# A change to a kernel

A Trainium2 kernel in raw Bass. Each change is traced through the code before it is run; then its result is given, and at the end why.

## The inputs

From the reference program:

~~~python
D_MODEL = 1024
BATCH = 1
SEQ = 256
DEPTH = 2
GRID_W = 64
CTX_LEN = 256
HEAD_DIM = 64
N_Q_HEADS = 12
N_KV_HEADS = 4
Q_PER_KV = N_Q_HEADS // N_KV_HEADS
ATTN_WIDTH = N_Q_HEADS * HEAD_DIM
KV_WIDTH = N_KV_HEADS * HEAD_DIM
N_FOURIER_GROUPS = 4
FOURIER_GROUP_DIM = 64
FOURIER_WIDTH = N_FOURIER_GROUPS * FOURIER_GROUP_DIM
MIX_WIDTH = ATTN_WIDTH + FOURIER_WIDTH
EVEN_IN_WIDTH = ATTN_WIDTH + 2 * KV_WIDTH + FOURIER_WIDTH
EVEN_SPLITS = (ATTN_WIDTH, ATTN_WIDTH + KV_WIDTH, ATTN_WIDTH + 2 * KV_WIDTH)
CONV_WIDTH = D_MODEL
CONV_K = 3
D_FF = 2816
N_EXPERTS = 8
TOP_K = 2
D_EXPERT = 3584
Q_BLOCK = 128
ROPE_THETA = 10000.0
ROPE_AXIS_DIM = HEAD_DIM // 2
NORM_EPS = 1e-6
N_EVEN = (DEPTH + 1) // 2
N_ODD = DEPTH // 2
kernel_name = 'hybrid_fourier_gqa_shortconv_moe_dit'
_drawn_inputs = setup_inputs
def setup_inputs(seed: int = 0) -> dict:
    key = jax.random.key(seed)
    ks = jax.random.split(key, 21)
    D = D_MODEL
    f32 = jnp.float32
    return {
        'x': jax.random.normal(ks[0], (BATCH, SEQ, D), f32),
        'c': jax.random.normal(ks[1], (BATCH, D), f32),
        'ctx': jax.random.normal(ks[2], (BATCH, CTX_LEN, D), f32),
        'c_ctx': jax.random.normal(ks[3], (D,), f32),
        'ada_w': _normal(ks[4], (DEPTH, D, 6 * D), D),
        'ada_b': 0.02 * jax.random.normal(ks[5], (DEPTH, 6 * D), f32),
        'norm_w': 1.0 + 0.05 * jax.random.normal(ks[6], (DEPTH, 4, D), f32),
        'e_w_in': _normal(ks[7], (N_EVEN, D, EVEN_IN_WIDTH), D),
        'e_q_gain': 1.0 + 0.05 * jax.random.normal(ks[8], (N_EVEN, HEAD_DIM), f32),
        'e_k_gain': 1.0 + 0.05 * jax.random.normal(ks[9], (N_EVEN, HEAD_DIM), f32),
        'e_w_out': _normal(ks[10], (N_EVEN, MIX_WIDTH, D), MIX_WIDTH),
        'e_ffn_gate': _normal(ks[11], (N_EVEN, D, D_FF), D),
        'e_ffn_up': _normal(ks[12], (N_EVEN, D, D_FF), D),
        'e_ffn_down': _normal(ks[13], (N_EVEN, D_FF, D), D_FF),
        'o_w_in': _normal(ks[14], (N_ODD, D, 3 * CONV_WIDTH), D),
        'o_conv_w': _normal(ks[15], (N_ODD, CONV_K, CONV_WIDTH), CONV_K),
        'o_w_out': _normal(ks[16], (N_ODD, CONV_WIDTH, D), CONV_WIDTH),
        'o_router': _normal(ks[17], (N_ODD, D, N_EXPERTS), D),
        'o_exp_gate': _normal(ks[18], (N_ODD, N_EXPERTS, D, D_EXPERT), D),
        'o_exp_up': _normal(ks[19], (N_ODD, N_EXPERTS, D, D_EXPERT), D),
        'o_exp_down': _normal(ks[20], (N_ODD, N_EXPERTS, D_EXPERT, D), D_EXPERT),
    }
def setup_inputs(seed=0):
    import zlib
    import numpy as np
    out = dict(_drawn_inputs(seed))
    spreads = {}
    factors = {'e_q_gain': 3.7, 'e_k_gain': 2.891}
    for name, (base, spread) in spreads.items():
        noise = np.random.default_rng([zlib.crc32(name.encode()), seed]).standard_normal(out[name].shape)
        drawn = base * np.exp(spread * noise) if base else spread * noise
        out[name] = jnp.asarray(drawn.astype(out[name].dtype))
    for name, factor in factors.items():
        out[name] = (out[name] * factor).astype(out[name].dtype)
    return out
~~~

## The kernel

This version passes the check below. Parts that the changes do not touch are left out, as marked.

~~~python
from contextlib import ExitStack
import numpy as np
import concourse.bass as bass
from concourse import mybir
P = 128
D = 1024
KD = D // P
SEQ = 256
TB = SEQ // P
CTX = 256
NKB = (SEQ + CTX) // P
HD = 64
NQ, NKV = 12, 4
PAIRS = NQ // 2
AW, KW, FW = NQ * HD, NKV * HD, 256
# ... lines 16 to 19 left out
E = 8
DE = 3584
NFE = DE // P
EPS = 1e-6
SCALE = HD ** -0.5
RING = 7
UNIT = 4096
BANK = 512
# ... lines 28 to 41 left out
def stream_order():
    order = [("mod", 0), ("mod", 2), ("win", 0), ("mod", 1), ("mod", 3), ("win", 1), ("win", 2)]
    ada0 = [("ada0", s, h) for s in range(4) for h in range(2)]
    ada1 = [("ada1", s, h) for s in range(6) for h in range(2)]
    order += ada0[:6] + [("wout", j) for j in range(2)] + ada0[6:]
# ... lines 47 to 56 left out
AT = {what: n for n, what in enumerate(ORDER)}
# ... lines 58 to 64 left out
C_ID, C_ONE, C_REV, C_PICK, C_ROWS, C_POW, C_EXP, C_TOK, C_END = 0, 128, 256, 264, 266, 270, 278, 286, 288
EMPTY = 65536.0
LAYOUTS = [(0, 64), (0, 128), (64, 32), (128, 32), (128, 64), (128, 128)]
def build(nc, stream, x_in, ctx_in, vecs, consts, rope, dft, gains, ada_b, norm_w, late, out):
    ctx = ExitStack()
    with ctx:
        def sb(name, shape, dt=F32):
            return ctx.enter_context(nc.sbuf_tensor(name, shape, dt))
        def sem(name):
            return ctx.enter_context(nc.semaphore(name))
        ring = sb("ring", [P, RING, UNIT])
        x = sb("x", [P, TB, D])
        hT = sb("hT", [P, KD, SEQ])
        xn = sb("xn", [P, TB, D])
        aT = sb("aT", [P, NFE * SEQ])
        hTe = sb("hTe", [P, KD, SEQ])
        acc = sb("acc", [P, 6 * D])
        gg = sb("gg", [P, 2, D])
# ... lines 83 to 85 left out
        ab = sb("ab", [P, 5, 2, KD])
# ... lines 87 to 93 left out
        rows_store = nc.dram_tensor("rows_store", (SEQ, D), F32).ap()
        slot_table = nc.dram_tensor("slot_table", (SEQ * E, 2), F32).ap()
        ps = ctx.enter_context(nc.psum_tensor("ps", [P, 8, BANK], F32))
        ident, ones, rev = cst[:, C_ID:C_ID + P], cst[:, C_ONE:C_ONE + P], cst[:, C_REV:C_REV + E]
        pick, pick_rows = cst[:, C_PICK:C_PICK + 2], cst[:, C_ROWS:C_ROWS + 4]
        pow8 = cst[0:1, C_POW:C_POW + E]
# ... lines 100 to 113 stand in the diff
        dftD = aT[:, 5120:5376].rearrange("p (b n) -> p b n", b=2)
        roped = aT[:, 5376:5888]
        rope_t = aT[:, 5888:6400].rearrange("p (w c b n) -> p w c b n", w=2, c=2, b=TB)
        gain_t = aT[:, 6400:6656].rearrange("p (w c n) -> p w c n", w=2, c=2)
        rotated = aT[:, 6656:7168]
        fA = [roped, rotated]
# ... lines 120 to 122 left out
        aT_e = aT[:, :].rearrange("p (u b n) -> p u b n", b=2, n=256)
# ... lines 124 to 126 left out
        y_sum = acc[:, 0:2048].rearrange("p (b d) -> p b d", b=TB)
        y_slot = acc[:, 2048:4096].rearrange("p (b d) -> p b d", b=2)
        empties = aT[:, 5632:5664]
        sel = acc[:, 4096:4608].rearrange("p (b s) -> p b s", b=TB)
        slot_list = acc[:, 4608:4704].rearrange("p (c w) -> p c w", w=2)
        entry = acc[:, 4704:4712].rearrange("p (b j w) -> p b j w", b=TB, w=2)
        selT = acc[:, 5120:5632].rearrange("p (b t) -> p b t", b=2)
        iota, before = acc[:, 5632:5888], acc[:, 5888:6016]
        def small(a, n, w):
            return acc[:, 6016 + a:6016 + a + 2 * n].rearrange("p (b e) -> p b e", b=TB)[:, :, 0:w]
        logit, tmp8, first, second, chosen = (small(16 * i, 8, 8) for i in range(5))
        slot_of = small(80, 8, 8)
        landed = [sem(f"landed{s}") for s in range(RING)]
        used = [sem(f"used{s}") for s in range(RING)]
        small_in, x_in_s, ctx_in_s, tables_in = sem("small_in"), sem("x_in"), sem("ctx_in"), sem("tables_in")
        rows_in, bias_in, late_in = sem("rows_in"), sem("bias_in"), sem("late_in")
        acc_zero, tables_ok, psum_zero, eps_ok = sem("acc_zero"), sem("tables_ok"), sem("psum_zero"), sem("eps_ok")
        silu_ok, mod_sums, mod_ok = sem("silu_ok"), sem("mod_sums"), sem("mod_ok")
        dchain, achain, pchain = sem("dve_chain"), sem("act_chain"), sem("pool_chain")
        root, xn_ok, xT_ok, x_ok = sem("root"), sem("xn_ok"), sem("xT_ok"), sem("x_ok")
        hT_act, hT_dve, raw_act, raw_dve = sem("hT_act"), sem("hT_dve"), sem("raw_act"), sem("raw_dve")
        proj, square, ssum, qk_root = sem("proj"), sem("square"), sem("ssum"), sem("qk_root")
        head_ok, v_ok = sem("head_ok"), sem("v_ok")
        kT_ps, kT_ok, fA_ps, fA_ok, qT_ps, qT_ok, f_ps, f_ok = (
# ... lines 151 to 158 stand in the diff
        logit_ps, exp_in, exp_out, chosen_ok, rank_ps, width_ok = (
            sem(n) for n in ("logit_ps", "exp_in", "exp_out", "chosen_ok", "rank_ps", "width_ok"))
        sel_ok, gather_ps, hTe_act, hTe_dve = (
            sem(n) for n in ("sel_ok", "gather_ps", "hTe_act", "hTe_dve"))
        e_ps, e_silu, e_a, eT_ps, eT_ok, selT_ok, ye_ps, ye_act, ye_dve, comb_ps, comb_ok = (
            sem(n) for n in ("e_ps", "e_silu", "e_a", "eT_ps", "eT_ok", "selT_ok", "ye_ps", "ye_act", "ye_dve",
                             "comb_ps", "comb_ok"))
        table_empty, entries_ok, table_s, rows_out_s, lists_in, token_at_ok, rows_back = (
            sem(n) for n in ("table_empty", "entries_ok", "table_s", "rows_out", "lists_in", "token_at_ok", "rows_back"))
        stored = sem("stored")
# ... lines 169 to 173 left out
        def used_up(ins, what):
            ins.then_inc(used[AT[what] % RING], 1)
# ... lines 176 to 183 left out
        att = sb("att", [P, 3, TB * NQ])
# ... lines 185 to 208 left out
        def _(pool):
            pool.memset(acc[:, 0:4096], 0.0).then_inc(pchain, 1)
            wait_landed(pool, ("mod", 2))
            pool.dma_start(rope_t.rearrange("p w c b n -> p (w c b n)"), rope).then_inc(tables_in, 16)
            pool.dma_start(gain_t.rearrange("p w c n -> p (w c n)"), gains.to_broadcast([P, 256])).then_inc(tables_in, 16)
            pool.wait_ge(pchain, 1)
            pool.dma_start(acc[0:1, 0:4096], ada_b[0:1, 2048:6144]).then_inc(bias_in, 16)
            wait_landed(pool, ("mod", 3))
            pool.dma_start(dftL, dft[:, 0:1024].rearrange("p (b n) -> p b n", b=TB)).then_inc(tables_in, 16)
# ... lines 218 to 225 stand in the diff
            pool.memset(acc[:, :], 0.0).then_inc(pchain, 1)
            pool.wait_ge(pchain, 2)
            pool.dma_start(acc[0:1, :], ada_b[1:2, :]).then_inc(bias_in, 16)
            pool.wait_ge(head_ok, 8)
            pool.memset(empties, EMPTY).then_inc(pchain, 1)
# ... lines 231 to 233 left out
            for i in range(2):
                pool.dma_start(gg[:, i, :], norm_w[4 + 2 * i + 1:4 + 2 * i + 2, :].to_broadcast([P, D])).then_inc(rows_in, 16)
            pool.wait_ge(red_ps, 13)
            pool.dma_start(acc[:, 5632:6016], late).then_inc(late_in, 16)
            pool.wait_ge(xn_ok, 5 * TB)
            pool.dma_start(rows_store.rearrange("(b p) d -> p b d", p=P), xn[:, :, :]).then_inc(rows_out_s, 16)
# ... lines 240 to 257 left out
            for b, o in enumerate((1, 5)):
# ... lines 259 to 262 left out
            def fetch_rows(e):
                pool.wait_ge(gather_ps, 4 * e)
                for b in range(TB):
                    pool.indirect_dma_start(
                        out=xn[:, b, :], out_offset=None, in_=rows_store,
# ... lines 268 to 275 left out
        def _(act):
# ... lines 277 to 289 left out
            for b in range(TB):
                rms(x[:, b, :], xn[:, b, :], pre_stat(0, b), D)
            act.wait_ge(xT_ok, TB)
            for j in range(4):
                act.activation(hT[:, 2 * j:2 * j + 2, :].rearrange("p k t -> p (k t)"), ps[:, j, :],
                               ACT.Copy).then_inc(raw_act, 1)
            def take_mod(n):
                act.wait_ge(mod_rows, n + 1)
                act.activation(mod_part[:, n, :], ps[:, 4 + n % 2, :], ACT.Copy).then_inc(mod_part_ok, 1)
# ... lines 299 to 305 left out
            act.wait_ge(ctx_in_s, 16)
            for b in range(TB):
                rms(ctx_x[:, b, :], acc[:, 4096 + D * b:4096 + D * (b + 1)], pre_stat(1, b), D)
            take_mod(2)
            act.wait_ge(raw_dve, 4)
# ... lines 311 to 316 stand in the diff
                if blk < NKB:
                    dst = k_tok[:, blk, :]
                else:
                    dst = q_tok[:, blk % 2, (0 if blk < 6 else 512):(512 if blk < 6 else 768)]
                act.activation(dst, ps[:, blk, 0:nh * HD], ACT.Square).then_inc(square, 1)
                if blk < NKB:
                    act.activation(v_tok[:, blk, :], ps[:, blk, 256:512], ACT.Copy).then_inc(v_ok, 1)
                elif blk >= 6:
                    act.activation(f_tok[:, blk % 2, :], ps[:, blk, 256:512], ACT.Copy).then_inc(v_ok, 1)
# ... lines 326 to 341 stand in the diff
                    act.wait_ge(probT_ps, m + 1)
                    if m >= 4:
                        act.wait_ge(pv, (m - 4) // 2 + 1)
                    act.activation(probsT[:, m % 4, :], ps[:, 4 + m % 2, :], ACT.Copy).then_inc(probT_ok, 1)
                if n < TB * NQ:
                    act.wait_ge(negmax, n + 1)
                    if n >= 4:
# ... lines 349 to 355 stand in the diff
            def post_pre(post, pre):
                for b in range(TB):
                    act.wait_ge(y_ps, TB * post + b + 1)
                    rms(y_bank(b).rearrange("p a n -> p (a n)"), xn[:, b, :], post_stat(post, b), D)
# ... lines 360 to 365 stand in the diff
                                       scale=ab[:, pre, 0, k:k + 1]).then_inc(hT_act, 1)
            post_pre(0, 2)
            for j in range(NF):
                act.wait_ge(gu_ps, j + 1)
                act.activation(gated[:, j % 4, :], ps[:, j % 4, 0:SEQ], ACT.Silu).then_inc(silu_out, 1)
            post_pre(1, 3)
            for j in range(KD):
# ... lines 373 to 375 left out
                act.activation(conv_c[:, j % 2, :], ps[:, 2 * (j % 2), SEQ:2 * SEQ], ACT.Copy).then_inc(c_out, 1)
            post_pre(2, 4)
# ... lines 378 to 390 left out
            with act.Fori(0, E) as e:
                act.reg_alu(which, widths, 7, ALU.bitwise_and)
                act.reg_alu(widths, widths, 3, ALU.logical_shift_right)
                def take_turned(u):
                    act.wait_ge(eT_ps, e * GU_UNITS + u + 1)
                    act.activation(aT_e[:, u, :, :].rearrange("p b n -> p (b n)"), ps[:, 6 + u % 2, :],
                                   ACT.Copy).then_inc(eT_ok, 1)
# ... lines 398 to 412 left out
                for b in (1, 0):
                    act.wait_ge(ye_ps, e * 4 + 4 - 2 * b)
                    act.activation(y_slot[:, b, 0:BANK], ps[:, 4 + 2 * b, :], ACT.Copy).then_inc(ye_act, 1)
# ... lines 416 to 418 left out
            for b in range(TB):
                act.wait_ge(comb_ok, 4 * E + 2 * b + 2)
                rms(y_sum[:, b, :], xn[:, b, :], post_stat(3, b), D)
# ... lines 422 to 426 left out
        def _(dve):
# ... lines 428 to 441 left out
            for b in range(TB):
                norm_rows(x[:, b, :], xn[:, b, :], pre_stat(0, b))
            dve.wait_ge(small_in, 32)
            def shift_scale(h):
                ks = slice(KD // 2 * h, KD // 2 * (h + 1))
# ... lines 447 to 470 left out
            def ada_unit(layer, s, h, parts=range(4), cols=slice(0, D)):
                what = (f"ada{layer}", s, h)
                if parts[0] == 0 and cols.start == 0:
                    if s == 0 and h == 0:
                        dve.wait_ge(bias_in, 16 * (layer + 1))
                    wait_landed(dve, what)
                dst = acc[:, s * D:(s + 1) * D][:, cols]
                for k in parts:
                    last = dve.scalar_tensor_tensor(out=dst, in0=slot(what)[:, k * D:(k + 1) * D][:, cols],
                                                    scalar=silu_c[:, 4 * h + k, 0:1], in1=dst,
                                                    op0=ALU.mult, op1=ALU.add)
                    if k < 3 or cols.stop < D:
                        link(last)
                if parts[-1] < 3 or cols.stop < D:
                    return
                used_up(last, what)
                n = AT[what]
                dve.wait_ge(used[n % RING], n // RING + 1)
                dve.sem_inc(ada_acc, 1)
            def head_block(blk):
                nh = HEADS[blk]
                w = 1 if blk < NKB else 0
                if blk < NKB:
                    dst = k_tok[:, blk, :]
                else:
                    dst = q_tok[:, blk % 2, (0 if blk < 6 else 512):(512 if blk < 6 else 768)]
                heads = dst.rearrange("p (h d) -> p h d", d=HD)
                dve.wait_ge(square, blk + 1)
                dve.tensor_reduce(hcols(0, blk), heads, AX, ALU.add).then_inc(ssum, 1)
                dve.wait_ge(qk_root, blk + 1)
                link(dve.reciprocal(hcols(2, blk), hcols(1, blk)))
                link(dve.tensor_tensor(heads, ps[:, blk, 0:nh * HD].rearrange("p (h d) -> p h d", d=HD),
                                       hcols(2, blk).unsqueeze(2).to_broadcast([P, nh, HD]), ALU.mult))
                if 2 <= blk < NKB:
                    dve.tensor_tensor(heads, heads, gain_t[:, 1, 0:1, :].to_broadcast([P, nh, HD]),
                                      ALU.mult).then_inc(head_ok, 1)
                    return
                b = blk % 2
                dve.tensor_tensor(roped[:, 0:nh * HD].rearrange("p (h d) -> p h d", d=HD), heads,
                                  rope_t[:, w, 0, b:b + 1, :].to_broadcast([P, nh, HD]), ALU.mult)
                for a in range(2):
                    part = dst.rearrange("p (h x a d) -> p h x a d", x=2, a=2, d=16)[:, :, :, 1 - a, :]
                    to = rotated[:, 0:nh * HD].rearrange("p (h x a d) -> p h x a d", x=2, a=2, d=16)[:, :, :, a, :]
                    tab = rope_t[:, w, 1, b, :].rearrange("p (x a d) -> p x a d", x=2, a=2)[:, :, a, :]
                    last = dve.tensor_tensor(to, part, tab.unsqueeze(1).to_broadcast([P, nh, 2, 16]), ALU.mult)
                link(last)
                dve.tensor_tensor(dst, roped[:, 0:nh * HD], rotated[:, 0:nh * HD], ALU.add).then_inc(head_ok, 1)
                dve.wait_ge(head_ok, blk + 1)
            dve.wait_ge(tables_in, 64)
            for w in range(2):
                for c in range(2):
                    last = dve.tensor_tensor(rope_t[:, w, c, :, :], rope_t[:, w, c, :, :],
# ... lines 523 to 549 stand in the diff
                    dve.wait_ge(pv, m // 2 + 1)
                    dve.tensor_copy(mixT[:, i, b * P:(b + 1) * P], ps[:, 6 + b, 0:P]).then_inc(o_ok, 1)
            def gate_half(i, bank):
                half = gg[:, i // 2, (i % 2) * BANK:(i % 2 + 1) * BANK]
                dve.tensor_tensor(half, half, ps[:, bank, :], ALU.mult).then_inc(red_ok, 1)
            def rows_out(bank):
                dve.tensor_copy(red_rows, ps[:, bank, :]).then_inc(rows_ok, 1)
            def factors(pre, bank, g):
                def blocks(a):
                    return a.rearrange("p (r m) -> p r m", m=4)
                src = ps[:, bank, 0:16].rearrange("p (m r) -> p r m", r=4)
                dve.tensor_copy(blocks(ab[:, pre, 1, :]), src[:, 0:2, :])
                dve.scalar_tensor_tensor(out=blocks(ab[:, pre, 0, :]), in0=src[:, 2:4, :], scalar=1.0,
                                         in1=blocks(vec[:, V_G + KD * g:V_G + KD * (g + 1)]), op0=ALU.add,
                                         op1=ALU.mult).then_inc(red_ok, 1)
            dve.wait_ge(rows_in, 32)
# ... lines 566 to 578 stand in the diff
                    dve.wait_ge(root, roots[0])
                    link(dve.reciprocal(st[2], st[1]))
                    link(dve.scalar_tensor_tensor(out=xn[:, b, :], in0=y_bank(b).rearrange("p a n -> p (a n)"),
# ... lines 582 to 593 stand in the diff
                dve.tensor_tensor(aT[:, j * SEQ:(j + 1) * SEQ], gated[:, j % 4, :], ps[:, j % 4, SEQ:2 * SEQ],
                                  ALU.mult).then_inc(a_ok, 1)
                if j == 3:
                    for i in range(2):
                        dve.wait_ge(red_ps, 5 + i)
                        gate_half(2 + i, 4 + i)
                if j % 2 and ADA1_FROM <= j // 2 < ADA1_FROM + 6:
                    ada_unit(1, *units1[j // 2 - ADA1_FROM])
            dve.wait_ge(red_ps, 7)
            rows_out(7)
            dve.wait_ge(red_ps, 8)
            factors(3, 0, 2)
            post_pre(1, 3)
            link(dve.memset(conv_in, 0.0))
            for j in range(KD):
# ... lines 609 to 618 left out
                dve.tensor_tensor(aT[:, j * SEQ:(j + 1) * SEQ], conv_s[:, r, :], ps[:, 2 * r, 0:SEQ],
                                  ALU.mult).then_inc(z_ok, 1)
                if 1 <= j < 7:
                    ada_unit(1, *units1[5 + j])
            dve.wait_ge(red_ps, 9)
            rows_out(7)
            dve.wait_ge(rows_in, 64)
            for i in range(4):
                dve.wait_ge(red_ps, 10 + i)
                gate_half(i, i)
            for i in range(4):
                dve.memset(y_sum[:, i // 2, (i % 2) * BANK:(i % 2 + 1) * BANK], 0.0).then_inc(comb_ok, 1)
            dve.wait_ge(red_ps, 14)
            factors(4, 0, 3)
            post_pre(2, 4)
# ... lines 634 to 693 left out
            def weigh(e):
# ... lines 695 to 706 left out
                for b, r in enumerate((list0, list1)):
# ... lines 708 to 711 left out
            with dve.Fori(0, E) as e:
# ... lines 713 to 719 left out
                for b in (1, 0):
                    dve.wait_ge(ye_ps, e * 4 + 3 - 2 * b)
                    dve.tensor_copy(y_slot[:, b, BANK:2 * BANK], ps[:, 5 + 2 * b, :]).then_inc(ye_dve, 1)
                with dve.If(e < E - 1):
                    take_gather(e * 4 + 4)
                for i in range(4):
                    dve.wait_ge(comb_ps, e * 4 + i + 1)
                    part = y_sum[:, i // 2, (i % 2) * BANK:(i % 2 + 1) * BANK]
                    dve.tensor_tensor(part, part, ps[:, 4 + i, :], ALU.add).then_inc(comb_ok, 1)
            for b in range(TB):
# ... lines 730 to 733 left out
                link(dve.scalar_tensor_tensor(out=xn[:, b, :], in0=y_sum[:, b, :], scalar=st[2],
                                              in1=gg[:, 1, :], op0=ALU.mult, op1=ALU.mult))
                dve.tensor_tensor(x[:, b, :], x[:, b, :], xn[:, b, :], ALU.add).then_inc(x_ok, 1)
        @block.tensor
        def _(pe):
            def turn_rows(src, bank0, order):
                for b in range(TB):
                    pe.wait_ge(xn_ok, order * TB + b + 1)
                    for k in range(KD):
                        last = pe.transpose(ps[:, bank0 + k // 2, (k % 2) * SEQ + b * P:(k % 2) * SEQ + (b + 1) * P],
                                            src[:, b, k * P:(k + 1) * P], ident)
# ... lines 745 to 747 left out
            turn_rows(xn, 0, 0)
            def mod_products(n):
# ... lines 750 to 752 left out
                for half in range(2):
                    for r in range(4):
                        last = pe.matmul(ps[32 * r:32 * r + 2, 4 + n % 2, :], silu_c[:, 2 * r + half, :],
                                         w[:, 2 * r + half, :], start=(half == 0), stop=(half == 1))
                last.then_inc(mod_rows, 1)
            def mod_columns(n):
                pe.wait_ge(mod_part_ok, n + 1)
                j = (0, 2, 1, 3)[n]
                for m in range(4):
# ... lines 762 to 764 left out
                    if m == 0:
                        used_up(last, ("mod", j))
                return last
            def project_in(blk, ks):
                unit = ("win", 0 if blk < 4 else 1 if blk < 6 else 2)
                lhs, lhs_ok = (hTc, hT_act) if blk in (2, 3) else (hT, hT_dve)
                b = blk % 2
                w = slot(unit).rearrange("p (k n) -> p k n", k=KD)
                for k in ks:
# ... lines 774 to 777 left out
                    if k == 0 and blk in (4, 6):
                        used_up(last, {4: ("win", 0), 6: ("win", 1)}[blk])
# ... lines 780 to 786 left out
            wait_landed(pe, ("win", 0))
# ... lines 788 to 797 left out
            pe.wait_ge(raw_dve, 3)
            mod_columns(2)
            mod_columns(3).then_inc(mod_sums, 1)
            project_in(3, halves[0])
            for blk in range(4):
# ... lines 803 to 844 stand in the diff
                                             fA[j][:, c * SEQ:(c + 1) * SEQ], start=(c == 0), stop=(c == 1))
                    last.then_inc(f_ps, 1)
                m = n - 3
                if 0 <= m < TB * NQ:
                    pe.wait_ge(norm_p, m + 1)
                    if m >= 2:
                        pe.wait_ge(probT_ok, m - 1)
                    for b in range(NKB):
                        last = pe.transpose(ps[:, 4 + m % 2, b * P:(b + 1) * P],
                                            probs[:, m % 4, b * P:(b + 1) * P], ident)
                    last.then_inc(probT_ps, 1)
                m = n - 5
# ... lines 857 to 862 stand in the diff
                        pe.wait_ge(o_ok, m // 2 - 1)
                    for kb in range(NKB):
                        for a in range(2):
                            kv = 2 * (i // 3) + a
                            last = pe.matmul(ps[a * HD:(a + 1) * HD, 6 + b, 0:P], v_tok[:, kb, kv * HD:(kv + 1) * HD],
# ... lines 868 to 874 stand in the diff
            def sum_rows(c, bank, before=None):
                for r in range(4):
                    last = pe.matmul(ps[32 * r:32 * (r + 1), bank, :], ones[:, 0:32],
                                     acc[:, c + r * BANK:c + (r + 1) * BANK], start=True, stop=True)
                    if r == 0 and before:
                        used_up(last, before)
                last.then_inc(red_ps, 1)
            def columns(bank):
                for m in range(4):
# ... lines 884 to 890 stand in the diff
                    last = pe.transpose(ps[:, 4 + 2 * b + k // 4, (k % 4) * P:(k % 4 + 1) * P],
                                        xn[:, b, k * P:(k + 1) * P], ident)
                    if k == 0 and before:
                        used_up(last, before)
                last.then_inc(xT_ok, 1)
            def wait_hT(pre, b, k):
                half = KD // 2
                pe.wait_ge(hT_act if k < half else hT_dve, KD + KD * (pre - 2) + half * b + k % half + 1)
            def project(units, per_unit, nblocks, lhs, pre, inserted, lhs_ok=None):
                for b in range(TB):
                    for k in range(nblocks):
                        unit = units[k // per_unit]
                        if b == 0 and k % per_unit == 0:
                            wait_landed(pe, unit)
                        w = slot(unit).rearrange("p (k n) -> p k n", k=per_unit)
                        if (b, k) in inserted:
                            inserted[b, k]()
                        if b == 0 and lhs_ok is not None:
                            pe.wait_ge(lhs_ok, k + 1)
                        if b == 1 and k == nblocks - 2:
                            turn(pre, 0)
                        for h in range(2):
                            last = pe.matmul(ps[:, 4 + 2 * b + h, :], lhs(k)[:, b * P:(b + 1) * P],
                                             w[:, k % per_unit, h * BANK:(h + 1) * BANK],
                                             start=(k == 0), stop=(k == nblocks - 1))
                        if b == TB - 1 and (k % per_unit == per_unit - 1 or k == nblocks - 1) and k < nblocks - 1:
                            used_up(last, unit)
# ... lines 918 to 927 stand in the diff
                for g in range(2):
                    for k in range(KD):
                        last = pe.matmul(ps[:, j % 4, g * SEQ + t0:g * SEQ + t1], w[:, j % 2, g, k, :],
                                         hT[:, k, t0:t1], start=(k == 0), stop=(k == KD - 1))
                        if before and (g, k) == (0, 0):
                            used_up(last, before)
# ... lines 934 to 937 left out
            for j in range(4):
                if j == 2:
                    wait_landed(pe, ("gu", 1))
                if j == 3:
                    turn(2, 1, ("wout", 1))
# ... lines 943 to 947 left out
            for j in range(4, NF):
# ... lines 949 to 952 left out
                if j == 5:
                    pe.wait_ge(ada_acc, 8)
                    for i in range(2):
                        c = 3 * D + i * BANK
                        pe.matmul(ps[:, 4 + i, :], ones, acc[:, c:c + BANK], start=True, stop=True).then_inc(red_ps, 1)
            pe.wait_ge(ada_acc, 8 + 4)
            sum_rows(0, 7, ("gu", NF // 2 - 1))
            pe.wait_ge(red_ok, 5)
# ... lines 961 to 964 left out
            project([("down", j) for j in range(-(-NF // 4))], 4, NF, lambda k: aT[:, k * SEQ:(k + 1) * SEQ], 3,
                    {(1, 0): columns_ffn}, a_ok)
            pe.wait_ge(red_ok, 6)
            def conv_products(i, t0, t1):
# ... lines 969 to 971 left out
                for k in range(KD):
                    last = pe.matmul(ps[:, bank, c + t0:c + t1], w[:, i % 4, k, :], hT[:, k, t0:t1],
                                     start=(k == 0), stop=(k == KD - 1))
                    if k == 0 and i % 4 == 0 and i >= 8:
                        used_up(last, ("owin", i // 4 - 1))
# ... lines 977 to 988 left out
            for i in range(3 * KD):
# ... lines 990 to 997 left out
                elif i == 3:
                    used_up(last, ("owin", 0))
            pe.wait_ge(ada_acc, 8 + 12)
            sum_rows(3 * D, 7, ("owin", 5))
            def gates_conv():
                pe.wait_ge(z_ok, KD)
                for i in range(4):
                    c = (5 if i >= 2 else 2) * D + (i % 2) * BANK
                    pe.matmul(ps[:, i, :], ones, acc[:, c:c + BANK], start=True, stop=True).then_inc(red_ps, 1)
            def columns_conv():
                pe.wait_ge(rows_ok, 3)
                pe.wait_ge(red_ok, 10)
                columns(0)
            project([("owout", 0), ("owout", 1)], 4, KD, lambda k: aT[:, k * SEQ:(k + 1) * SEQ], 4,
                    {(0, KD - 2): gates_conv, (1, 0): columns_conv}, z_ok)
            pe.wait_ge(red_ok, 11)
            router = vec[:, V_ROUTER:V_ROUTER + KD * E].rearrange("p (k e) -> p k e", e=E)
            for b in range(TB):
                if b == 1:
                    turn(4, 1)
                for k in range(KD):
# ... lines 1019 to 1021 left out
                    if (b, k) == (0, 0):
                        used_up(last, ("owout", 1))
# ... lines 1024 to 1031 left out
            def gather():
                for j in range(4):
                    for i in range(2):
                        for b in range(TB):
                            last = pe.matmul(ps[:, j, i * SEQ:(i + 1) * SEQ], xn[:, b, (2 * j + i) * P:(2 * j + i + 1) * P],
                                             sel[:, b, :], start=(b == 0), stop=(b == TB - 1))
                    last.then_inc(gather_ps, 1)
            def turn_expert(e):
                pe.wait_ge(rows_back, e * 32 + 32)
                pe.wait_ge(e_a, e * GU_UNITS + GU_UNITS)
                for j in range(4):
                    for i in range(2):
                        for b in range(TB):
                            last = pe.transpose(ps[:, j, i * SEQ + b * P:i * SEQ + (b + 1) * P],
                                                xn[:, b, (2 * j + i) * P:(2 * j + i + 1) * P], ident)
# ... lines 1047 to 1160 left out
            def combine(e, width):
# ... lines 1162 to 1165 left out
                for b, (s0, n) in enumerate(blocks):
                    for i in range(4):
                        t, h = i // 2, i % 2
                        rows, y0 = (slice(0, P), h * BANK) if n == P else (slice(64 * h, 64 * (h + 1)), 0)
# ... lines 1170 to 1194 left out
def kernel(**inputs):
# ... lines 1196 to 1205 left out
    def rows(w, j):
# ... lines 1207 to 1211 left out
    for n, (kind, *j) in enumerate(ORDER):
        if kind == "mod":
            half = ada_w[0, :, :, j[0] // 2, (j[0] % 2) * BANK:(j[0] % 2 + 1) * BANK]
# ... lines 1215 to 1280 left out
~~~

## The check

Each version is built for the chip and then run in the instruction-level simulator with its race detector on. The run must end, and the outputs must be finite and agree with the reference within bounds. A version can fail by a data race, a semaphore race, a deadlock, NaN or inf, wrong values, a read of memory that it has not written, or a refusal by the build. The simulator fills memory that was never written with NaN and refuses most reads of bytes that still belong to an earlier tile. The race detector takes semaphore waits and drains, with what follows from them, as order. Queue order serves between TensorE's matmuls and transposes, except in the row-tile case below; on another engine it does not order a compute instruction's write after an earlier compute instruction's read, whatever the distance. It also counts as data races, when nothing orders them, two engines on one PSUM bank and 32-partition quadrant, reads included; two matmuls from different row tiles of one tiling mode into one bank and quadrant; and two Pool instructions in which different Q7 cores both read or both write the same 16 partitions, the cores being counted from each operand's start partition. A wait on an engine's compute instruction covers its earlier compute instructions. Most reads of SBUF or PSUM bytes last written under another tensor's name are refused, padding included.

## Change 1, to the kernel above

~~~diff
--- before.py
+++ after.py
@@ -100,14 +100,14 @@
         expert_ids, token_ids = cst[:, C_EXP:C_EXP + E], cst[:, C_TOK:C_TOK + TB]
         ctx_x = hTe[:, :, :].rearrange("p k t -> p (k t)").rearrange("p (b d) -> p b d", b=TB)
         hTc = acc[:, 4096:6144].rearrange("p (k t) -> p k t", k=KD)
-        kz = acc[:, 4096:6144].rearrange("p (j t) -> p j t", j=NKV)
+        kT = acc[:, 4096:5120].rearrange("p (j t) -> p j t", j=NKV // 2)
         mod_part = xn[:, :, :].rearrange("p b (h n) -> p (b h) n", h=2)
         qT = hTe[:, 0:PAIRS, :]
         mixT = hT
         q_tok = aT[:, 0:1536].rearrange("p (b n) -> p b n", b=TB)
         k_tok = aT[:, 1536:2560].rearrange("p (b n) -> p b n", b=NKB)
-        probs = aT[:, 0:2048].rearrange("p (r n) -> p r n", r=4)
-        probsT = aT[:, 3584:5632].rearrange("p (r n) -> p r n", r=4)
+        probs = xn[:, :, :].rearrange("p b (h n) -> p (b h) n", h=2)
+        probsT = aT[:, 0:2048].rearrange("p (r n) -> p r n", r=4)
         v_tok = aT[:, 2560:3584].rearrange("p (b n) -> p b n", b=NKB)
         f_tok = aT[:, 3584:4096].rearrange("p (b n) -> p b n", b=TB)
         dftL = aT[:, 4096:5120].rearrange("p (b n) -> p b n", b=TB)
@@ -151,8 +151,8 @@
             sem(n) for n in ("kT_ps", "kT_ok", "fA_ps", "fA_ok", "qT_ps", "qT_ok", "f_ps", "f_ok"))
         score, negmax, prob, probT_ps, probT_ok, pv, o_ok = (
             sem(n) for n in ("score", "negmax", "prob", "probT_ps", "probT_ok", "pv", "o_ok"))
-        y_ps, kz_zero, norm_p, mod_rows, mod_part_ok = (
-            sem(n) for n in ("y_ps", "kz_zero", "norm_p", "mod_rows", "mod_part_ok"))
+        y_ps, norm_p, mod_rows, mod_part_ok = (
+            sem(n) for n in ("y_ps", "norm_p", "mod_rows", "mod_part_ok"))
         red_ps, red_ok, rows_ok, ada_acc = sem("red_ps"), sem("red_ok"), sem("rows_ok"), sem("ada_acc")
         gu_ps, silu_out, a_ok = sem("gu_ps"), sem("silu_out"), sem("a_ok")
         c_out, z_ok, conv_ps = sem("c_out"), sem("z_ok"), sem("conv_ps")
@@ -218,8 +218,6 @@
             pool.dma_start(dftD, dft[:, 1024:1280].rearrange("p (b n) -> p b n", b=2)).then_inc(tables_in, 16)
             for i in range(2):
                 pool.dma_start(gg[:, i, :], norm_w[2 * i + 1:2 * i + 2, :].to_broadcast([P, D])).then_inc(rows_in, 16)
-            pool.wait_ge(proj, 4)
-            pool.memset(kz, 0.0).then_inc(kz_zero, 1)
             pool.wait_ge(red_ps, 6)
             pool.wait_ge(score, TB * NQ)
             pool.wait_ge(f_ps, 1)
@@ -311,6 +309,9 @@
             shift_scale_ctx(0)
             take_mod(3)
             shift_scale_ctx(1)
+            def take_queries(j):
+                act.activation(qT[:, 2 * j:2 * j + 2, :].rearrange("p k t -> p (k t)"), ps[:, 4 + j, :],
+                               ACT.Copy).then_inc(qT_ok, 1)
             for blk in range(8):
                 nh = HEADS[blk]
                 act.wait_ge(proj, blk + 1)
@@ -326,16 +327,14 @@
                 act.wait_ge(ssum, blk + 1)
                 act.activation(hcols(1, blk), hcols(0, blk), ACT.Sqrt, bias=eps[:, 0:1],
                                scale=1.0 / HD).then_inc(qk_root, 1)
-            act.wait_ge(kz_zero, 1)
-            act.wait_ge(kT_ps, 2)
-            for j in range(2):
-                for a in range(2):
-                    rows = slice(a * HD, (a + 1) * HD)
-                    act.activation(kz[rows, 2 * j + a, :], ps[rows, j, :], ACT.Copy).then_inc(kT_ok, 1)
-            act.wait_ge(qT_ps, 1)
-            for j in range(3):
-                act.activation(qT[:, 2 * j:2 * j + 2, :].rearrange("p k t -> p (k t)"), ps[:, 4 + j, :],
-                               ACT.Copy).then_inc(qT_ok, 1)
+                if blk == 5:
+                    for j in range(NKV // 2):
+                        act.wait_ge(kT_ps, j + 1)
+                        act.activation(kT[:, j, :], ps[:, j, :], ACT.Copy).then_inc(kT_ok, 1)
+                if blk == 6:
+                    act.wait_ge(qT_ps, 1)
+                    for j in range(2):
+                        take_queries(j)
             for n in range(TB * NQ + 3):
                 m = n - 3
                 if m >= 0:
@@ -349,7 +348,10 @@
                         act.wait_ge(probT_ps, n - 3)
                     act.activation(probs[:, n % 4, :], ps[:, n % 4, :], ACT.Exp, bias=att[:, 0, n:n + 1],
                                    accum_out=att[:, 1, n:n + 1]).then_inc(prob, 1)
-                if n == 2:
+                if n == 1:
+                    act.wait_ge(qT_ps, 2)
+                    take_queries(2)
+                if n == 4:
                     act.wait_ge(f_ps, 1)
                     act.activation(mixT[:, 6:8, :].rearrange("p k t -> p (k t)"), ps[:, 7, :],
                                    ACT.Copy).then_inc(f_ok, 1)
@@ -360,6 +362,8 @@
                     act.wait_ge(x_ok, TB * post + b + 1)
                     rms(x[:, b, :], xn[:, b, :], pre_stat(pre, b), D)
                     act.wait_ge(xT_ok, TB * pre + b + 1)
+                    if pre == 2 and b == 0:
+                        act.wait_ge(red_ok, 3)
                     for k in range(KD // 2):
                         act.activation(hT[:, k, b * P:(b + 1) * P], ps[:, 4 + 2 * b, k * P:(k + 1) * P],
                                        ACT.Identity, bias=ab[:, pre, 1, k:k + 1],
@@ -523,27 +527,26 @@
                                              gain_t[:, w, c:c + 1, :].to_broadcast([P, TB, HD]), ALU.mult)
             link(last)
             head_block(0)
-            for n, blks in enumerate([(1,), (2,), (3, 4, 5, 6, 7)]):
+            for n, blks in enumerate([(1,), (2,), (3, 4, 5, 6)]):
                 ada_unit(0, n // 2, n % 2)
                 for blk in blks:
                     head_block(blk)
-            dve.wait_ge(fA_ps, 1)
-            for j in range(2):
-                dve.tensor_copy(fA[j], ps[:, 2 + j, :]).then_inc(fA_ok, 1)
             for n in range(TB * NQ + 6):
                 if n < TB * NQ:
                     dve.wait_ge(score, n + 1)
                     dve.tensor_reduce(att[:, 0, n:n + 1], ps[:, n % 4, :], AX, ALU.max,
                                       negate=True).then_inc(negmax, 1)
+                if n == 1:
+                    head_block(7)
+                    dve.wait_ge(fA_ps, 1)
+                    for j in range(2):
+                        dve.tensor_copy(fA[j], ps[:, 2 + j, :]).then_inc(fA_ok, 1)
                 m = n - 1
                 if 0 <= m < TB * NQ:
                     dve.wait_ge(prob, m + 1)
                     link(dve.reciprocal(att[:, 2, m:m + 1], att[:, 1, m:m + 1]))
                     dve.tensor_scalar(probs[:, m % 4, :], probs[:, m % 4, :], att[:, 2, m:m + 1], None,
                                       ALU.mult).then_inc(norm_p, 1)
-                if n < TB * NQ:
-                    unit, half, k = 3 + n // 8, (n // 4) % 2, n % 4
-                    ada_unit(0, unit // 2, unit % 2, [k], slice(half * BANK, (half + 1) * BANK))
                 m = n - 6
                 if m >= 0 and m % 2:
                     i, b = m // 4, (m // 2) % 2
@@ -566,13 +569,15 @@
             for i in range(2):
                 dve.wait_ge(red_ps, i + 1)
                 gate_half(i, i)
+            for n in range(3, 6):
+                ada_unit(0, n // 2, n % 2)
             dve.wait_ge(red_ps, 3)
             rows_out(2)
-            ada_unit(0, 3, 0)
-            ada_unit(0, 3, 1)
-            dve.wait_ge(red_ps, 4)
-            factors(2, 2, 1)
-            def post_pre(post, pre):
+            def attention_factors():
+                dve.wait_ge(red_ps, 4)
+                factors(2, 2, 1)
+                dve.wait_ge(red_ok, 3)
+            def post_pre(post, pre, last_factors=None):
                 for b in range(TB):
                     st = post_stat(post, b)
                     roots[0] += 1
@@ -582,12 +587,16 @@
                                                   scalar=st[2], in1=gg[:, post % 2, :], op0=ALU.mult, op1=ALU.mult))
                     dve.tensor_tensor(x[:, b, :], x[:, b, :], xn[:, b, :], ALU.add).then_inc(x_ok, 1)
                     norm_rows(x[:, b, :], xn[:, b, :], pre_stat(pre, b))
+                    if b == 0 and last_factors is not None:
+                        last_factors()
                     dve.wait_ge(xT_ok, TB * pre + b + 1)
                     for k in range(KD // 2, KD):
                         dve.tensor_scalar(hT[:, k, b * P:(b + 1) * P], ps[:, 5 + 2 * b, (k % 4) * P:(k % 4 + 1) * P],
                                           ab[:, pre, 0, k:k + 1], ab[:, pre, 1, k:k + 1], ALU.mult,
                                           ALU.add).then_inc(hT_dve, 1)
-            post_pre(0, 2)
+            post_pre(0, 2, attention_factors)
+            ada_unit(0, 3, 0)
+            ada_unit(0, 3, 1)
             units1 = [(s, h) for s in range(6) for h in range(2)]
             for j in range(NF):
                 dve.wait_ge(silu_out, j + 1)
@@ -803,42 +812,57 @@
                 project_in(blk, halves[1]).then_inc(proj, 1)
             pe.wait_ge(raw_dve, 4)
             pe.wait_ge(mod_ok, 2)
+            def turn_queries(pairs):
+                for i in pairs:
+                    for b in range(TB):
+                        last = pe.transpose(ps[:, 4 + i // 2, (i % 2) * SEQ + b * P:(i % 2) * SEQ + (b + 1) * P],
+                                            q_tok[:, b, i * P:(i + 1) * P], ident)
+                last.then_inc(qT_ps, 1)
             for blk in range(4, 8):
                 if blk % 2 == 0:
                     wait_landed(pe, ("win", blk // 2 - 1))
                 project_in(blk, range(KD)).then_inc(proj, 1)
-            pe.wait_ge(head_ok, 4)
-            pe.wait_ge(v_ok, 4)
-            for j in range(2):
-                for b in range(NKB):
-                    last = pe.transpose(ps[:, j, b * P:(b + 1) * P], k_tok[:, b, j * P:(j + 1) * P], ident)
-                    if j == 0 and b == 0:
-                        used_up(last, ("win", 2))
-                last.then_inc(kT_ps, 1)
+                if blk == 5:
+                    pe.wait_ge(head_ok, 4)
+                    pe.wait_ge(v_ok, 4)
+                    for j in range(NKV // 2):
+                        for b in range(NKB):
+                            last = pe.transpose(ps[:, j, b * P:(b + 1) * P], k_tok[:, b, j * P:(j + 1) * P], ident)
+                        last.then_inc(kT_ps, 1)
+                if blk == 6:
+                    pe.wait_ge(head_ok, 6)
+                    turn_queries(range(4))
+            def scores(n):
+                i, b = n // 4, (n // 2) % 2
+                for half in range(2):
+                    keys = slice(half * SEQ, (half + 1) * SEQ)
+                    for a in range(2):
+                        rows = slice(a * HD, (a + 1) * HD)
+                        last = pe.matmul(ps[:, (n + a) % 4, keys], qT[rows, i, b * P:(b + 1) * P], kT[rows, i // 3, keys],
+                                         start=True, stop=True)
+                        if half:
+                            last.then_inc(score, 1)
+            pe.wait_ge(kT_ok, 2)
+            pe.wait_ge(qT_ok, 2)
+            scores(0)
             pe.wait_ge(v_ok, 6)
             pe.wait_ge(tables_in, 64)
             for j in range(2):
                 for b in range(TB):
                     last = pe.matmul(ps[:, 2 + j, :], f_tok[:, b, j * P:(j + 1) * P], dftL[:, b, :],
                                      start=(b == 0), stop=(b == TB - 1))
+                    if j == 0 and b == 0:
+                        used_up(last, ("win", 2))
             last.then_inc(fA_ps, 1)
             pe.wait_ge(head_ok, 8)
-            for i in range(PAIRS):
-                for b in range(TB):
-                    last = pe.transpose(ps[:, 4 + i // 2, (i % 2) * SEQ + b * P:(i % 2) * SEQ + (b + 1) * P],
-                                        q_tok[:, b, i * P:(i + 1) * P], ident)
-            last.then_inc(qT_ps, 1)
-            pe.wait_ge(kT_ok, 4)
-            pe.wait_ge(qT_ok, 3)
+            turn_queries(range(4, PAIRS))
             pe.wait_ge(fA_ok, 2)
             for n in range(TB * NQ + 5):
-                if n < TB * NQ:
-                    i, b, a = n // 4, (n // 2) % 2, n % 2
+                if n and n < TB * NQ and n % 2 == 0:
                     if n >= 4:
-                        pe.wait_ge(prob, n - 3)
-                    pe.matmul(ps[:, n % 4, :], qT[:, i, b * P:(b + 1) * P], kz[:, 2 * (i // 3) + a, :],
-                              start=True, stop=True).then_inc(score, 1)
-                if n == 2:
+                        pe.wait_ge(prob, n - 2)
+                    scores(n)
+                if n == 4:
                     for j in range(2):
                         for c in range(2):
                             last = pe.matmul(ps[:, 7, j * SEQ:(j + 1) * SEQ], dftD[:, c, :],
@@ -857,6 +881,8 @@
                 if m >= 0 and m % 2:
                     i, b = m // 4, (m // 2) % 2
                     pe.wait_ge(probT_ok, m + 1)
+                    if m == 1:
+                        pe.wait_ge(qT_ok, 3)
                     if m == 3:
                         pe.wait_ge(f_ok, 1)
                     if m >= 5:
@@ -868,7 +894,7 @@
                                              probsT[:, (m - 1 + a) % 4, kb * P:(kb + 1) * P],
                                              start=(kb == 0), stop=(kb == NKB - 1))
                     last.then_inc(pv, 1)
-            pe.wait_ge(ada_acc, 6)
+            pe.wait_ge(ada_acc, 2)
             pe.wait_ge(prob, TB * NQ)
             for i in range(2):
                 pe.matmul(ps[:, i, :], ones, acc[:, i * BANK:(i + 1) * BANK], start=True, stop=True).then_inc(red_ps, 1)
@@ -884,7 +910,6 @@
                     last = pe.matmul(ps[:, bank, 4 * m:4 * m + 4], red_rows[:, m * P:(m + 1) * P], pick_rows,
                                      start=True, stop=True)
                 last.then_inc(red_ps, 1)
-            sum_rows(D, 2)
             def turn(pre, b, before=None):
                 pe.wait_ge(xn_ok, TB * pre + b + 1)
                 for k in range(KD):
@@ -918,10 +943,13 @@
                     last.then_inc(y_ps, 1)
             pe.wait_ge(probT_ok, TB * NQ)
             pe.wait_ge(o_ok, TB * PAIRS)
+            def sums_attention():
+                pe.wait_ge(ada_acc, 6)
+                sum_rows(D, 2)
             def columns_attention():
                 pe.wait_ge(rows_ok, 1)
                 columns(2)
-            project([("wout", 0), ("wout", 1)], 4, KD, lambda k: mixT[:, k, :], 2, {(1, 0): columns_attention})
+            project([("wout", 0), ("wout", 1)], 4, KD, lambda k: mixT[:, k, :], 2, {(1, 1): sums_attention, (1, 3): columns_attention})
             pe.wait_ge(red_ok, 3)
             def gu_products(j, t0, t1, before=None):
                 w = slot(("gu", j // 2)).rearrange("p (f g k n) -> p f g k n", f=2, g=2, k=KD)
~~~

### Trace

1. Hunks in order.
 - Views: `kz` (acc 4096:6144) becomes `kT` (acc 4096:5120). `probs` moves to `xn`, and `probsT` moves to aT 0:2048.
 - `kz_zero` is dropped, and so is Pool's `memset(kz)` with its `proj` wait.
 - ACT: the K copies go into blk 5, query copies 0 and 1 into blk 6, query copy 2 to n == 1, and the Fourier copy to n == 4. `post_pre` gains a `red_ok` 3 wait.
 - DVE: head_block(7) and the fA copies move to n == 1. ada units 3..5 leave the attention loop, units (3,0) and (3,1) follow `post_pre`, and `factors` goes inside it.
 - PE: K transposes and the query transposes of pairs 0 to 3 go inside the projection loop. `scores(n)` issues 64-row matmuls for two heads. `used_up(win 2)` moves to the first fA product. The gate wait becomes `ada_acc` 2. `sum_rows(D, 2)` and the columns are inserted at (1,1) and (1,3).

2. K path. After project_in(5), PE waits `head_ok` 4 and `v_ok` 4, then transposes into banks 0 and 1. DVE reads of banks 0..3 end by `head_ok` 4. ACT's square and v copies end by `v_ok` 4. Does writing `kT` over `hTc` race? The last `hTc` reads are project_in(3), earlier on PE than the transposes behind `kT_ps`, which ACT awaits. Each j spans 512 columns, so two fill 4096:5120 exactly, and every byte is written before `kT_ok` 2. Pool's zeros are no longer needed, because only the 64 rows of one head enter each product.

3. Can the projection loop stall? PE's blk 5 wait needs head blocks 0..3. DVE reaches block 3 after ada units 0, 1 and 2, which are ORDER entries 7, 8 and 9. Entry 9 takes slot 2, held by ("win", 0), which is released at k == 0 of project_in(4), before PE's wait. ACT at blk 5 has already given `qk_root` 6. At blk 6 PE waits `head_ok` 6, and head block 5 needs only `qk_root` 6. No cycle appears.

4. Query path. `turn_queries(range(4))` writes banks 4 and 5 from columns 0:512, filled by blocks 4 and 5; `head_ok` 6 covers those writes and DVE's reads of the two banks. ACT's squares there precede `ssum`. Pairs 4 and 5 go to bank 6 after `head_ok` 8 and `v_ok` 6, so block 6's bank is free. ACT copies it after `qT_ps` 2. The first PV product into bank 6 (m == 1) waits `qT_ok` 3. Scores first use pair 4 at n = 16, after that wait at n = 6.

5. The circular-looking start: ACT blk 7 waits `ssum` 8, which DVE gives only at n == 1, after `score` 2. PE gives `score` 1 and 2 from `scores(0)`, needing `kT_ok` 2 and `qT_ok` 2, both issued by ACT in blk 5 and blk 6. So DVE reduces banks 0 and 1, sends `negmax` 2, runs block 7 and gets `qk_root` 8. fA needs `v_ok` 6, given before ACT's `ssum` wait. PE then passes `head_ok` 8 and `fA_ok` 2. ACT's n = 1 `qT_ps` 2 wait follows. The start closes without a cycle.

6. Are the 64-row matmuls a bank fault? n is even, so a = 0 writes banks 0 or 2 from rows 0:64, and a = 1 writes banks 1 or 3 from rows 64:128. No score bank is ever written by both row tiles. Each half has `start=True` and disjoint columns. The second start clears bits, not data, and nothing accumulates, so the PSUM page of the Trainium skill makes this harmless. The increment sits on half 1, in the same row tile as half 0 of that bank.

7. Could the two `score` increments come in the wrong order? n + 1 belongs to a = 0 and n + 2 to a = 1. The check does not grant queue order to two matmuls from different row tiles of one tiling mode into one bank and quadrant, so this deserves care. The Trainium skill's TensorE page says matmuls start and complete in program order even when row tiles overlap. On that, `score` n + 1 means a = 0. A small doubt stays over how strictly the detector counts such a pair.

8. Loop by hand.
 - n = 2: scores into banks 2 and 3, freed by `fA_ok` 2.
 - n = 4: waits `prob` 2, so banks 0 and 1 are read out; then the f products go to bank 7, which block 7 left by `head_ok` 8 and `v_ok` 6.
 - n = 6: waits `prob` 4 (ACT n = 3, needing `probT_ps` 1 from PE n = 3), then transposes m = 3, then PV m = 1.
 - n = 8: waits `prob` 6. ACT n = 5 needs `probT_ps` 3 (PE n = 5) and `negmax` 6 (score 6, PE n = 4). PV m = 3 into bank 7 waits `f_ok` 1, given at ACT n = 4.
 - n = 10: waits `o_ok` 1, from DVE n = 7.
 - n = 22: waits `prob` 20, and the score total reaches 24.
 Every wait looks backward.

9. New homes. `xn` last held `mod_part`, read by mod_columns(3) before the score matmuls, and ACT's first exp follows `negmax`. Slot reuse keeps the `probT_ps` n - 3 wait. The next `xn` writer, ACT's rms, waits `y_ps`, after all transposes and `norm_p` 24. `probsT` covers q_tok and part of k_tok. Their last PE reads precede `probT_ps` 1, and block 7's DVE writes precede `head_ok` 8. v_tok begins at 2560, clear of 2048. dftL, dftD and the fA buffers are no longer overwritten, so moving f to n == 4 is safe.

10. Pool's later `memset(acc)` waits `red_ps` 6, `score` 24 and `f_ps` 1, so `kT` and the ada sums are done. `empties` lies inside `roped`, but `f_ps` 1 has passed by then.

11. ada and ring. Gates read acc 0:1024, units (0,0) and (0,1): `ada_acc` 2 is right. `sum_rows(D, 2)` reads 1024:3072, units 2..5: `ada_acc` 6 is right. wout 0 is entry 13, slot 6, freed by the fA product after project_in(7). wout 1 is entry 14, slot 0, freed by unit 0. Units 6 and 7 are entries 15 and 16, freed by units 1 and 2. Entries 17, 18 and 19 need units 3..5, done before `post_pre`. Entry 22 needs unit 6, after `post_pre`, whose second block needs turn(2,1), and so gu 1. Where gu 1 stands is left out. The known blockage begins only at entry 22; wout 1's own slot at 21 is released by that turn, as previously.

12. Inserted work. At b = 1, k = 1 PE waits `ada_acc` 6, which depends on gates only. DVE then copies rows (`rows_ok` 1), and k = 3 gives `red_ps` 4. At k = 6 `turn(2, 0)` waits `xn_ok` 5, which DVE gives before `last_factors`. DVE then runs `factors` and waits `red_ok` 3; ACT waits the same before reading `ab`. Bank 2 is apart from the open accumulations in 6 and 7, and `prob` 24 freed it. Where `red_rows` lies is left out, but its write stays between the gates and `post_pre`.

13. `red_ps` numbering stays gates 1 and 2, rows 3, columns 4, then 5 and 6 at j == 5 after `ada_acc` 8. DVE finishes units 6 and 7 before its gu loop, so that wait is met.

14. No printed line fails. The riskiest new access is the row-tiled score pair. It is closed by `ps[:, (n + a) % 4, keys]`, which keeps each row tile to its own banks, and by the `prob` n - 2 wait. The forecast is a pass, with residual risk in the detector's view of the `score` increments.

Verdict before the run: it passes the check (chance of passing: 80 in 100).

### Result

The version passed the check. It also gave the right result on a Trainium2 chip.

## Why change 1 passed

A near version failed with a data race:

~~~text
RaceCondition: Single-core race (core 0)
READ(ab) without proper synchronization with prior op WRITE(ab) which is DVE instruction #206, but this READ is only synchronized with DVE instructions through #204.
Prior Instruction I-1232 : DVE TensorScalarPtr out=[dt.float32@ab_set+32:[[80, 128], [1, 8]]] in=[dt.float32@ps_set+1026:[[4096, 128], [1, 2], [4, 4]], 1, dt.float32@vec_set+40:[[152, 128], [1, 8]]] op0=AluOpType.add reverse0=False op1=AluOpType.mult reverse1=False apply_transpose=False is_tensor_scalar_addr=False is_scalar_tensor_tensor=True is_tensor_tensor_scan=False negate_second_output=False  update:S[red_ok]++1
[cut]
~~~

From that version to this one:

~~~diff
--- before.py
+++ after.py
@@ -363,4 +363,6 @@
                     rms(x[:, b, :], xn[:, b, :], pre_stat(pre, b), D)
                     act.wait_ge(xT_ok, TB * pre + b + 1)
+                    if pre == 2 and b == 0:
+                        act.wait_ge(red_ok, 3)
                     for k in range(KD // 2):
                         act.activation(hT[:, k, b * P:(b + 1) * P], ps[:, 4 + 2 * b, k * P:(k + 1) * P],
@@ -575,4 +577,5 @@
                 dve.wait_ge(red_ps, 4)
                 factors(2, 2, 1)
+                dve.wait_ge(red_ok, 3)
             def post_pre(post, pre, last_factors=None):
                 for b in range(TB):
~~~

The easiest break is `ab[:, 2, ...]`. In the earlier kernel `factors(2, 2, 1)` ran before `post_pre(0, 2)`, so a wait on the later `xn_ok` covered it: the check says a wait on an engine's compute instruction covers its earlier compute instructions. Now `last_factors()` runs after `norm_rows`. The chain `xn_ok` 5, `turn(2, 0)`, `xT_ok` 5 therefore stops before the factors, for both ACT and DVE.

The near version's message shows this. DVE instruction #206 writes `ab_set+32`, which is `ab[:, 2, 0, :]`, from bank 2 and increments `red_ok`; the read was ordered only through #204. The reading engine is cut. ACT or DVE likely reads it as a scale, and #204 is likely the `xn_ok` producer.

This version adds `act.wait_ge(red_ok, 3)` and `dve.wait_ge(red_ok, 3)`. Two `gate_half` calls and `factors` make exactly 3. DVE needs its own wait: the Trainium skill's VectorE page measures a per-partition scalar operand read stale straight after its write, and says the DRAIN does not make that read safe.

The waits close no cycle. `columns(2)` is issued at (1, 3), `turn(2, 0)` at (1, 6), and the only wait inside `columns_attention` is `rows_ok` 1, which DVE gives before `post_pre`. The near version on a chip is not run.

The trace in hindsight. Step 12 decided it: it follows `xn_ok` 5 "before `last_factors`" and finds both `red_ok` 3 waits, though step 14 ranks the score pair as riskier. One slip in step 12: "`ada_acc` 6, which depends on gates only"; `ada_unit` also has `wait_landed(dve, what)`, and the attention loop precedes it. No cycle follows. The counts recheck: wout 0 is entry 13 in slot 6, units 6 and 7 are entries 15 and 16, and `score` reaches 24. The pass settles step 7's doubt for these increments in this detector. Step 11 rested on the left-out part of `stream_order` for gu 1, and step 12 on the left-out home of `red_rows`; the run met no fault there.

To carry over. When a producer is moved after the instruction whose semaphore used to cover it, recheck every reader's wait chain, including later reads on the producer's own engine, and where the chain no longer covers the producer, add a wait on its increment or on that of a later compute instruction of its engine, or, for reads on the producer's own engine, an explicit drain.
